# A change to a kernel

A Trainium2 kernel in Tile for eight cores. Each change is traced through the code before it is run; then its result is given, and at the end why.

## The reference

~~~python
import jax, jax.numpy as jnp
from jax import lax
import numpy as np
D_MODEL = 1024
BATCH = 1
SEQ = 2048
DEPTH = 1
D_MIX = D_MODEL
HEAD_DIM = 64
ATTN_WIDTH = D_MIX // 2
ATTN_HEADS = ATTN_WIDTH // HEAD_DIM
CONV_DIM = D_MIX - ATTN_WIDTH
CONV_GROUPS = 8
CONV_K = 3
D_FF = 2816
BLOCK_Q = 128
EPS = 1e-6
N_MOD = 6
IN_SPLITS = (ATTN_WIDTH, 2 * ATTN_WIDTH, 3 * ATTN_WIDTH, 3 * ATTN_WIDTH + ATTN_HEADS,
             3 * ATTN_WIDTH + ATTN_HEADS + CONV_DIM, 3 * ATTN_WIDTH + ATTN_HEADS + 2 * CONV_DIM)
D_IN = 3 * ATTN_WIDTH + ATTN_HEADS + 3 * CONV_DIM
kernel_name = "hymba_fox_shortconv_convffn_adaln"
def rmsnorm(x, g):
    xf = x.astype(jnp.float32)
    xf = xf * lax.rsqrt(jnp.mean(xf * xf, axis=-1, keepdims=True) + EPS)
    return (xf * g.astype(jnp.float32)).astype(x.dtype)
def causal_dwconv(u, w):
    s = u.shape[1]
    up = jnp.pad(u, ((0, 0), (CONV_K - 1, 0), (0, 0)))
    y = w[0] * up[:, 0:s]
    for k in range(1, CONV_K):
        y = y + w[k] * up[:, k:k + s]
    return y
def forgetting_attention(q, k, v, logf):
    b, s, h, dh = q.shape
    fcum = jnp.cumsum(logf, axis=1)
    fcum = jnp.transpose(fcum, (0, 2, 1))
    scale = 1.0 / np.sqrt(dh)
    outs = []
    for i in range(s // BLOCK_Q):
        q0, q1 = i * BLOCK_Q, (i + 1) * BLOCK_Q
        qb = q[:, q0:q1]
        kb = k[:, :q1]
        vb = v[:, :q1]
        logits = jnp.einsum('bqhd,bkhd->bhqk', qb, kb).astype(jnp.float32) * scale
        logits = logits + fcum[:, :, q0:q1, None] - fcum[:, :, None, :q1]
        q_pos = q0 + jnp.arange(BLOCK_Q)
        k_pos = jnp.arange(q1)
        causal = k_pos[None, :] <= q_pos[:, None]
        logits = jnp.where(causal[None, None], logits, -jnp.inf)
        p = jax.nn.softmax(logits, axis=-1).astype(v.dtype)
        outs.append(jnp.einsum('bhqk,bkhd->bqhd', p, vb))
    return jnp.concatenate(outs, axis=1)
def hybrid_layer(x, c_act, w_ada, b_ada, norm1_g, w_in, b_forget, q_norm_g, k_norm_g,
                 conv_mix_w, w_out, norm2_g, w_up, ffn_conv_w, w_down):
    b, s, _ = x.shape
    mod = (c_act @ w_ada + b_ada)[:, None, :]
    sh1, sc1, g1, sh2, sc2, g2 = jnp.split(mod, N_MOD, axis=-1)
    h = rmsnorm(x, norm1_g) * (1 + sc1) + sh1
    proj = h @ w_in
    q, k, v, fg, xin, bg, cg = jnp.split(proj, IN_SPLITS, axis=-1)
    q = rmsnorm(q.reshape(b, s, ATTN_HEADS, HEAD_DIM), q_norm_g)
    k = rmsnorm(k.reshape(b, s, ATTN_HEADS, HEAD_DIM), k_norm_g)
    v = v.reshape(b, s, ATTN_HEADS, HEAD_DIM)
    logf = jax.nn.log_sigmoid((fg + b_forget).astype(jnp.float32))
    attn = forgetting_attention(q, k, v, logf).reshape(b, s, ATTN_WIDTH)
    conv = bg * causal_dwconv(cg * xin, conv_mix_w)
    mixed = jnp.concatenate([attn, conv], axis=-1)
    x = x + g1 * (mixed @ w_out)
    h2 = rmsnorm(x, norm2_g) * (1 + sc2) + sh2
    u = causal_dwconv(h2 @ w_up, ffn_conv_w)
    u_gate, u_val = jnp.split(u, 2, axis=-1)
    y = (jax.nn.silu(u_gate) * u_val) @ w_down
    return x + g2 * y
def setup_float32(seed: int = 0) -> dict:
    key = jax.random.key(0)
    ks = jax.random.split(key, 16)
    f32 = jnp.float32
    nrm = lambda k, shape, std: jax.random.normal(k, shape, f32) * std
    return {
        "x": nrm(ks[0], (BATCH, SEQ, D_MODEL), 1.0),
        "c": nrm(ks[1], (BATCH, D_MODEL), 1.0),
        "w_ada": nrm(ks[2], (DEPTH, D_MODEL, N_MOD * D_MODEL), 0.5 * D_MODEL ** -0.5),
        "b_ada": nrm(ks[3], (DEPTH, N_MOD * D_MODEL), 0.02),
        "norm1_g": 1.0 + nrm(ks[4], (DEPTH, D_MODEL), 0.02),
        "w_in": nrm(ks[5], (DEPTH, D_MODEL, D_IN), D_MODEL ** -0.5),
        "b_forget": jax.random.uniform(ks[6], (DEPTH, ATTN_HEADS), f32, 1.0, 4.0),
        "q_norm_g": 1.0 + nrm(ks[7], (DEPTH, HEAD_DIM), 0.02),
        "k_norm_g": 1.0 + nrm(ks[8], (DEPTH, HEAD_DIM), 0.02),
        "conv_mix_w": nrm(ks[9], (DEPTH, CONV_K, CONV_DIM), CONV_K ** -0.5),
        "w_out": nrm(ks[10], (DEPTH, D_MIX, D_MODEL), D_MIX ** -0.5),
        "norm2_g": 1.0 + nrm(ks[11], (DEPTH, D_MODEL), 0.02),
        "w_up": nrm(ks[12], (DEPTH, D_MODEL, 2 * D_FF), D_MODEL ** -0.5),
        "ffn_conv_w": nrm(ks[13], (DEPTH, CONV_K, 2 * D_FF), CONV_K ** -0.5),
        "w_down": nrm(ks[14], (DEPTH, D_FF, D_MODEL), D_FF ** -0.5),
    }
def reference_float32(x, c, w_ada, b_ada, norm1_g, w_in, b_forget, q_norm_g, k_norm_g,
              conv_mix_w, w_out, norm2_g, w_up, ffn_conv_w, w_down):
    c_act = jax.nn.silu(c)
    for l in range(DEPTH):
        x = hybrid_layer(x, c_act, w_ada[l], b_ada[l], norm1_g[l], w_in[l], b_forget[l],
                         q_norm_g[l], k_norm_g[l], conv_mix_w[l], w_out[l], norm2_g[l],
                         w_up[l], ffn_conv_w[l], w_down[l])
    return x
_drawn_inputs = setup_float32
def setup_float32(seed=0):
    import zlib
    import numpy as np
    out = dict(_drawn_inputs(seed))
    spreads = {}
    factors = {'norm1_g': 6.038,
     'q_norm_g': 200.0,
     'k_norm_g': 200.0,
     'norm2_g': 63.172,
     'b_forget': 57.136}
    for name, (base, spread) in spreads.items():
        noise = np.random.default_rng([zlib.crc32(name.encode()), seed]).standard_normal(out[name].shape)
        drawn = base * np.exp(spread * noise) if base else spread * noise
        out[name] = __import__('jax').numpy.asarray(drawn.astype(out[name].dtype))
    for name, factor in factors.items():
        out[name] = (out[name] * factor).astype(out[name].dtype)
    return out
def setup_inputs():
    return {k: jnp.asarray(v).astype(jnp.bfloat16) for k, v in setup_float32(0).items()}
def reference(**inputs):
    out = reference_float32(**{k: v.astype(jnp.float32) for k, v in inputs.items()})
    return jax.tree.map(lambda v: v.astype(jnp.bfloat16), out)
~~~

## The kernel

This version passes the check below.

~~~python
import numpy as np
import concourse.bass as bass
import concourse.tile as tile
from concourse import mybir
BF = mybir.dt.bfloat16
F32 = mybir.dt.float32
ACT = mybir.ActivationFunctionType
ALU = mybir.AluOpType
AX = mybir.AxisListType
GROUPS = [list(range(8))]
EPS = 1e-6
NEG = -1e30
NF = 22
def input_shard_spec():
    cores = ("core_a", "core_b", "hbm")
    return {"w_ada": (None, None, cores), "b_ada": (None, cores)}
def kernel(tc, ins, outs):
    nc = tc.nc
    V, S, G, PE = nc.vector, nc.scalar, nc.gpsimd, nc.tensor
    pid = nc.partition_id()
    out = outs[0]
    x = ins["x"][0]
    w_in = ins["w_in"][0]
    w_up = ins["w_up"][0]
    w_down = ins["w_down"][0]
    w_out = ins["w_out"][0]
    S.preload_act_table_set("natural_log_exp_and_others")
    with (
        tc.sbuf_pool(name="wts", bufs=1) as wp,
        tc.sbuf_pool(name="keep", bufs=1) as kp,
        tc.psum_pool(name="ps", bufs=2) as pp,
    ):
        NB = [6, 6, 6, 4]
        RO = 73728
        R1 = RO + 16384
        wr = wp.tile([128, 8, 385], BF, name="wr", offset=RO)
        xt = [wp.tile([128, 1024], BF, name=f"xt{p}", offset=RO + 6176 + 2048 * p) for p in range(2)]
        xsend = [wp.tile([128, 8, 128], BF, name=f"xsend{p}", offset=RO + 10272 + 2048 * p) for p in range(2)]
        wada = wp.tile([128, 8, 768], BF, name="wada", offset=R1 + 32768)
        XT = [wp.tile([128, 8, 8, 128], BF, name=f"XT{p}", offset=R1 + 16384 * p) for p in range(2)]
        ident = kp.tile([128, 128], BF, name="ident")
        M1 = kp.tile([128, 128], BF, name="M1")
        M2 = kp.tile([128, 128], BF, name="M2")
        U = kp.tile([128, 128], F32, name="U")
        onesf = kp.tile([128, 128], F32, name="onesf")
        ones = kp.tile([128, 128], BF, name="ones")
        bones = kp.tile([128, 128], BF, name="bones")
        V.memset(ones[:], 1.0)
        V.memset(onesf[:], 1.0)
        V.memset(bones[:], 0.0)
        V.memset(bones[0:64, 0:64], 1.0)
        V.memset(bones[64:128, 64:128], 1.0)
        G.affine_select(out=ident[:], in_=ones[:], pattern=[[-1, 128]], compare_op=ALU.is_equal, fill=0.0, base=0, channel_multiplier=1)
        zb = kp.tile([128, 128], BF, name="zb")
        V.memset(zb[:], 0.0)
        G.affine_select(out=M1[:], in_=zb[:], pattern=[[-1, 128]], compare_op=ALU.is_ge, fill=NEG, base=0, channel_multiplier=1)
        G.affine_select(out=M2[:], in_=zb[:], pattern=[[1, 128]], compare_op=ALU.is_ge, fill=NEG, base=0, channel_multiplier=-1)
        G.affine_select(out=U[:], in_=onesf[:], pattern=[[1, 128]], compare_op=ALU.is_ge, fill=0.0, base=0, channel_multiplier=-1)
        mods = kp.tile([128, 8, 6], F32, name="mods")
        modf = mods[:].rearrange("p r j -> p (r j)")
        xTr = [kp.tile([128, 8, 130], BF, name=f"xTr{p}") for p in range(2)]
        mixs = [kp.tile([128, 8, 130], BF, name=f"mixs{p}") for p in range(2)]
        mixr = [kp.tile([128, 8, 130], BF, name=f"mixr{p}") for p in range(2)]
        hm = kp.tile([128, 1], F32, name="hm")
        n1g = kp.tile([128, 8], BF, name="n1g")
        n2g = kp.tile([128, 8], BF, name="n2g")
        a1 = kp.tile([128, 8], F32, name="a1")
        a2 = kp.tile([128, 8], F32, name="a2")
        fcw = kp.tile([128, 3, 44], BF, name="fcw")
        fcf = kp.tile([128, 3, 44], F32, name="fcf")
        epst = kp.tile([128, 1], F32, name="epst")
        V.memset(epst[:], EPS)
        with tc.sbuf_pool(name="ph1", bufs=1) as p1:
            SC = wp.tile([128, 10, 512], BF, name="SC", offset=49152)
            xh = SC[0:4, 8:10, :].rearrange("p a b -> p (a b)")
            xhat = [SC[:, 4 + 2 * p:6 + 2 * p, :].rearrange("p a b -> p (a b)") for p in range(2)]
            craw = p1.tile([128, 8], BF, name="craw")
            bada = p1.tile([128, 6], BF, name="bada")
            ws = p1.tile([128, 8, 385], BF, name="ws")
            gq = p1.tile([128, 1], BF, name="gq")
            cmw = p1.tile([64, 3], BF, name="cmw")
            bfg = p1.tile([1, 1], BF, name="bfg")
            nc.sync.dma_start(out=craw[:], in_=ins["c"][0].rearrange("(k p) -> p k", p=128))
            nc.sync.dma_start(out=wada[:, 0:4], in_=ins["w_ada"][0].rearrange("(k p) f -> p k f", p=128)[:, 0:4])
            nc.scalar.dma_start(out=xt[0][:], in_=x[bass.ds(pid * 128, 128), :])
            nc.sync.dma_start(out=wada[:, 4:8], in_=ins["w_ada"][0].rearrange("(k p) f -> p k f", p=128)[:, 4:8])
            nc.scalar.dma_start(out=xt[1][:], in_=x[bass.ds(pid * 128 + 1024, 128), :])
            nc.sync.dma_start(out=bada[:], in_=ins["b_ada"][0].rearrange("(j p) -> p j", p=128))
            nc.sync.dma_start(out=n1g[:], in_=ins["norm1_g"][0].rearrange("(k p) -> p k", p=128))
            w3 = w_in.rearrange("(k p) f -> p k f", p=128)
            segs = [(0, 0, 64), (512, 64, 64), (2568, 128, 64), (1544, 192, 64), (1024, 256, 64), (2056, 320, 64)]
            for src, dst, n in segs:
                nc.sync.dma_start(out=wr[:, :, dst:dst + n], in_=w3[:, :, bass.ds(pid * 64 + src, n)])
            nc.sync.dma_start(out=wr[:, :, 384:385], in_=w3[:, :, bass.ds(pid + 1536, 1)])
            for h, nm in ((0, "q_norm_g"), (64, "k_norm_g")):
                nc.sync.dma_start(out=gq[h:h + 64, :], in_=ins[nm][0].rearrange("(p o) -> p o", o=1))
            nc.sync.dma_start(out=bfg[:], in_=ins["b_forget"][0:1, bass.ds(pid, 1)])
            nc.sync.dma_start(out=cmw[:], in_=ins["conv_mix_w"][0].rearrange("t c -> c t")[bass.ds(pid * 64, 64), :])
            nc.sync.dma_start(out=xh[0:2, :], in_=x[bass.ds((pid * 128 + 2046) % 2048, 2), :])
            nc.sync.dma_start(out=xh[2:4, :], in_=x[bass.ds(pid * 128 + 1022, 2), :])
            hmt = nc.inline_tensor(np.concatenate([np.zeros((1, 128)), np.ones((7, 128))]).astype(np.float32), name="hmt")
            nc.sync.dma_start(out=hm[:], in_=hmt[bass.ds(pid, 1), :].rearrange("o p -> p o"))
            nc.sync.dma_start(out=n2g[:], in_=ins["norm2_g"][0].rearrange("(k p) -> p k", p=128))
            nc.sync.dma_start(out=fcw[:], in_=ins["ffn_conv_w"][0].rearrange("t (j p) -> p t j", p=128))
            ce = p1.tile([128, 8], F32, name="ce")
            cact = p1.tile([128, 8], BF, name="cact")
            S.activation(out=ce[:], in_=craw[:], func=ACT.Exp, scale=-1.0)
            V.tensor_scalar(out=ce[:], in0=ce[:], scalar1=1.0, scalar2=None, op0=ALU.add)
            V.reciprocal(ce[:], ce[:])
            V.tensor_tensor(out=cact[:], in0=ce[:], in1=craw[:], op=ALU.mult)
            for p in range(2):
                sq = SC[:, 2 * p:2 * p + 2, :].rearrange("p a b -> p (a b)")
                ss = p1.tile([128, 1], F32, name="ss", bufs=2)
                S.activation(out=sq, in_=xt[p][:], func=ACT.Square, accum_out=ss[:])
                S.activation(out=ss[:], in_=ss[:], func=ACT.Ln, scale=1.0 / 1024, bias=epst[:])
                S.activation(out=ss[:], in_=ss[:], func=ACT.Exp, scale=-0.5)
                V.tensor_scalar(out=xhat[p], in0=xt[p][:], scalar1=ss[:], scalar2=None, op0=ALU.mult)
                pt = pp.tile([128, 1024], BF, name="pt", tag="m", bufs=2)
                for k in range(8):
                    PE.transpose(pt[:, k * 128:k * 128 + 128], xhat[p][:, k * 128:k * 128 + 128], ident[:])
                xs2 = xsend[p][:].rearrange("p k f -> p (k f)")
                V.tensor_copy(xs2[:, 0:512], pt[:, 0:512])
                S.activation(out=xs2[:, 512:1024], in_=pt[:, 512:1024], func=ACT.Copy)
                with tc.collective(replica_groups=GROUPS, shared_outs=[XT[p][:]], sems=1) as cc:
                    inc = cc.remote_dma_broadcast_einops(XT[p][:], xsend[p][:], remote_sem=cc.sems[0], repeat="R p k f -> S p R k f")
                    cc.wait_inc(cc.sems[0], inc, acquire=[XT[p][:]])
                if p == 0:
                    pm = pp.tile([128, 512], F32, name="pm", tag="m", bufs=2)
                    for j in range(6):
                        for k in range(8):
                            PE.matmul(pm[:, j:j + 1], wada[:, k, j * 128:j * 128 + 128], cact[:, k:k + 1], start=(k == 0), stop=(k == 7))
                    modl = p1.tile([128, 6], F32, name="modl")
                    V.tensor_tensor(out=modl[:], in0=pm[:, 0:6], in1=bada[:], op=ALU.add)
                    with tc.collective(replica_groups=GROUPS, shared_outs=[mods[:]], sems=1) as cc:
                        inc = cc.remote_dma_broadcast_einops(mods[:], modl[:], remote_sem=cc.sems[0], repeat="R p j -> S p R j")
                        cc.wait_inc(cc.sems[0], inc, acquire=[mods[:]])
            wub = [wp.tile([128, 8, 2, 768], BF, name=f"wub{b}", offset=24576 * b) for b in range(3)]
            wu4 = w_up.rearrange("(k p) (h f) -> p k h f", p=128, h=2)
            for b in range(3):
                for h in range(2):
                    for q in range(2):
                        G.tensor_copy(wub[b][0:1, 4 * q, h, 0:1], XT[1][0:1, 0, 0, 0:1])
                        nc.sync.dma_start(out=wub[b][:, 4 * q:4 * q + 4, h], in_=wu4[:, 4 * q:4 * q + 4, h, 768 * b:768 * b + 768])
            V.scalar_tensor_tensor(out=a1[:], in0=modf[:, 8:16], scalar=1.0, in1=n1g[:], op0=ALU.add, op1=ALU.mult)
            V.scalar_tensor_tensor(out=a2[:], in0=modf[:, 32:40], scalar=1.0, in1=n2g[:], op0=ALU.add, op1=ALU.mult)
            sh1 = p1.tile([128, 8], BF, name="sh1")
            V.tensor_copy(sh1[:], modf[:, 0:8])
            V.tensor_copy(fcf[:], fcw[:])
            for k in range(8):
                V.tensor_scalar(out=ws[:, k], in0=wr[:, k], scalar1=a1[:, k:k + 1], scalar2=None, op0=ALU.mult)
            pb = pp.tile([128, 512], F32, name="pb", tag="m", bufs=2)
            for m in range(2):
                for k in range(8):
                    PE.matmul(pb[:, m:m + 1], wr[:, k, m * 128:m * 128 + 128], sh1[:, k:k + 1], start=(k == 0), stop=(k == 7))
            bias = p1.tile([128, 2], F32, name="bias")
            V.tensor_copy(bias[:], pb[:, 0:2])
            pb2 = pp.tile([128, 512], F32, name="pb2", tag="m", bufs=2)
            for k in range(8):
                PE.matmul(pb2[0:1, 0:129], sh1[:, k:k + 1], wr[:, k, 256:385], start=(k == 0), stop=(k == 7))
            brow = p1.tile([1, 129], F32, name="brow")
            V.tensor_copy(brow[:], pb2[0:1, 0:129])
            V.tensor_tensor(out=brow[:, 128:129], in0=brow[:, 128:129], in1=bfg[:], op=ALU.add)
            pb3 = pp.tile([128, 512], F32, name="pb3", tag="m", bufs=2)
            PE.matmul(pb3[:, 0:129], onesf[0:1, :], brow[:], start=True, stop=True)
            biasr = p1.tile([128, 129], F32, name="biasr")
            V.tensor_copy(biasr[:], pb3[:, 0:129])
            gqf = p1.tile([128, 1], F32, name="gqf")
            V.tensor_scalar(out=gqf[0:64], in0=gq[0:64], scalar1=0.125, scalar2=None, op0=ALU.mult)
            V.tensor_copy(gqf[64:128], gq[64:128])
            cmf = p1.tile([64, 3], F32, name="cmf")
            V.tensor_copy(cmf[:], cmw[:])
            for p in range(2):
                ptr = pp.tile([128, 1024], BF, name="ptr", tag="m", bufs=2)
                for k in range(8):
                    PE.transpose(ptr[:, k * 128:k * 128 + 128], xt[p][:, k * 128:k * 128 + 128], ident[:])
                V.tensor_copy(xTr[p][:, :, 2:130], ptr[:].rearrange("p (k f) -> p k f", k=8))
            pth = pp.tile([128, 8, 4], BF, name="pth", tag="m", bufs=2)
            for k in range(8):
                PE.transpose(pth[:, k, :], xh[:, k * 128:k * 128 + 128], ident[0:4, 0:4])
            wout = wp.tile([128, 8, 1024], BF, name="wout", offset=RO)
            for half in range(2):
                nc.sync.dma_start(
                    out=wout[64 * half:64 * half + 64],
                    in_=w_out[512 * half:512 * half + 512, :].rearrange("(r p) f -> p r f", p=64),
                )
            for p in range(2):
                V.tensor_copy(xTr[p][:, :, 0:2], pth[:, :, 2 * p:2 * p + 2])
            QA = p1.tile([128, 2048], BF, name="QA")
            KA = p1.tile([128, 2048], BF, name="KA")
            VB = p1.tile([128, 16, 132], BF, name="VB")
            PR = p1.tile([64, 2050], BF, name="PR")
            FG = p1.tile([128, 16], F32, name="FG")
            PF = p1.tile([128, 17], F32, name="PF")
            G.memset(QA[64:128, :], 0.0)
            G.memset(KA[64:128, :], 0.0)
            G.memset(KA[64:67, :], 1.0)
            G.memset(QA[96:99, :], 1.0)
            G.memset(VB[:, :, 64:66], 1.0)
            G.memset(PR[:, 0:2], 0.0)
            G.memset(PF[:, 0:1], 0.0)
            G.memset(mixs[0][:, 0, 0:2], 0.0)
            def split(src, n, name, terms):
                sp = p1.tile([128, n, terms], BF, name="sp" + name, bufs=4)
                V.tensor_copy(sp[:, :, 0], src)
                if terms == 2:
                    V.tensor_tensor(out=sp[:, :, 1], in0=src, in1=sp[:, :, 0], op=ALU.subtract)
                    return sp
                r = p1.tile([128, n], F32, name="r" + name, bufs=2)
                V.tensor_tensor(out=r[:], in0=src, in1=sp[:, :, 0], op=ALU.subtract)
                V.tensor_copy(sp[:, :, 1], r[:])
                V.tensor_tensor(out=sp[:, :, 2], in0=r[:], in1=sp[:, :, 1], op=ALU.subtract)
                return sp
            def rows(sp, n, terms, dst):
                pr = pp.tile([128, 512], F32, name="prow", tag="m", bufs=2)
                for t in range(n):
                    PE.matmul(pr[0:terms, t * 128:t * 128 + 128], sp[:, t, :], ident[:], start=True, stop=True)
                S.activation(out=dst, in_=pr[0:terms, 0:128 * n], func=ACT.Copy)
            def proj(c):
                p, s0 = c // 2, 4 * (c % 2)
                cols = slice(512 * c, 512 * c + 512)
                pq = pp.tile([128, 512], F32, name="pq", tag="a", bufs=2)
                for k in range(8):
                    PE.matmul(pq[:], ws[:, k, 0:128], XT[p][:, s0:s0 + 4, k, :], start=(k == 0), stop=(k == 7))
                qs = p1.tile([128, 512], F32, name="qs", bufs=2)
                sq = p1.tile([128, 512], BF, name="qsq", bufs=2)
                S.activation(out=sq[:], in_=pq[:], func=ACT.Square, bias=bias[:, 0:1])
                S.activation(out=qs[:], in_=pq[:], func=ACT.Identity, bias=bias[:, 0:1])
                pss = pp.tile([128, 512], F32, name="pss", tag="m", bufs=2)
                PE.matmul(pss[:], bones[:], sq[:], start=True, stop=True)
                rq = p1.tile([128, 512], F32, name="rq", bufs=2)
                S.activation(out=rq[:], in_=pss[:], func=ACT.Ln, scale=1.0 / 64, bias=epst[:])
                S.activation(out=rq[:], in_=rq[:], func=ACT.Exp, scale=-0.5)
                V.scalar_tensor_tensor(out=QA[0:64, cols], in0=qs[0:64], scalar=gqf[0:64], in1=rq[0:64], op0=ALU.mult, op1=ALU.mult)
                V.scalar_tensor_tensor(out=KA[0:64, cols], in0=qs[64:128], scalar=gqf[64:128], in1=rq[64:128], op0=ALU.mult, op1=ALU.mult)
                pc = pp.tile([128, 512], F32, name="pc", tag="a", bufs=2)
                for k in range(8):
                    PE.matmul(pc[:], ws[:, k, 128:256], XT[p][:, s0:s0 + 4, k, :], start=(k == 0), stop=(k == 7))
                cgs = p1.tile([64, 512], BF, name="cgs", bufs=2)
                S.activation(out=cgs[:], in_=pc[0:64], func=ACT.Identity, bias=bias[0:64, 1:2])
                V.scalar_tensor_tensor(out=PR[:, 512 * c + 2:512 * c + 514], in0=pc[64:128], scalar=bias[64:128, 1:2], in1=cgs[:], op0=ALU.add, op1=ALU.mult)
                pbg = pp.tile([64, 512], BF, name="pbg", tag="m", bufs=2)
                for t in range(4):
                    i = 4 * c + t
                    pv = pp.tile([128, 512], F32, name="pv", tag="a", bufs=2)
                    for k in range(8):
                        PE.matmul(pv[:, 0:129], XT[p][:, s0 + t, k, :], ws[:, k, 256:385], start=(k == 0), stop=(k == 7))
                    V.tensor_tensor(
                        out=VB[:, i, :].rearrange("p (a b) -> p a b", a=2)[:, :, 0:64],
                        in0=pv[:, 0:128].rearrange("p (a b) -> p a b", a=2),
                        in1=biasr[:, 0:128].rearrange("p (a b) -> p a b", a=2),
                        op=ALU.add,
                    )
                    V.tensor_tensor(out=FG[:, i:i + 1], in0=pv[:, 128:129], in1=biasr[:, 128:129], op=ALU.add)
                    PE.transpose(pbg[:, t * 128:t * 128 + 128], VB[:, i, 66:130], ident[:])
                t1 = p1.tile([64, 512], F32, name="t1", bufs=1)
                G.tensor_scalar(out=t1[:], in0=PR[:, 512 * c:512 * c + 512], scalar1=cmf[:, 0:1], scalar2=None, op0=ALU.mult)
                V.scalar_tensor_tensor(out=t1[:], in0=PR[:, 512 * c + 1:512 * c + 513], scalar=cmf[:, 1:2], in1=t1[:], op0=ALU.mult, op1=ALU.add)
                V.scalar_tensor_tensor(out=t1[:], in0=PR[:, 512 * c + 2:512 * c + 514], scalar=cmf[:, 2:3], in1=t1[:], op0=ALU.mult, op1=ALU.add)
                V.tensor_tensor(
                    out=mixs[p][64:128, s0:s0 + 4, 2:130],
                    in0=pbg[:].rearrange("p (t f) -> p t f", t=4),
                    in1=t1[:].rearrange("p (t f) -> p t f", t=4),
                    op=ALU.mult,
                )
                z = FG[:, 4 * c:4 * c + 4]
                az = p1.tile([128, 4], F32, name="az", bufs=2)
                lf = p1.tile([128, 4], F32, name="lf", bufs=2)
                V.scalar_tensor_tensor(out=az[:], in0=z, scalar=-1.0, in1=z, op0=ALU.mult, op1=ALU.max)
                S.activation(out=az[:], in_=az[:], func=ACT.Exp, scale=-1.0)
                S.activation(out=az[:], in_=az[:], func=ACT.Ln, bias=1.0)
                V.scalar_tensor_tensor(out=lf[:], in0=z, scalar=0.0, in1=az[:], op0=ALU.min, op1=ALU.subtract)
                V.tensor_tensor_scan(out=PF[:, 4 * c + 1:4 * c + 5], data0=onesf[:, 0:4], data1=lf[:], initial=PF[:, 4 * c:4 * c + 1], op0=ALU.mult, op1=ALU.add)
                pf = pp.tile([128, 512], F32, name="pf", tag="m", bufs=2)
                PE.matmul(pf[:, 0:4], U[:], lf[:], start=True, stop=False)
                PE.matmul(pf[:, 0:4], onesf[:], PF[:, 4 * c:4 * c + 4], start=False, stop=True)
                nfc = p1.tile([128, 4], F32, name="nfc", bufs=2)
                V.tensor_scalar(out=nfc[:], in0=pf[:, 0:4], scalar1=-1.0, scalar2=None, op0=ALU.mult)
                rows(split(nfc[:], 4, "f", 3), 4, 3, KA[96:99, cols])
            PTs = {}
            def a1_(i):
                n = (i + 1) * 128
                nch = (n + 511) // 512
                mx = p1.tile([128, 4], F32, name="mx", bufs=4)
                nm = p1.tile([128, 1], F32, name="nm", bufs=4)
                for ch in range(nch):
                    w = min(512, n - 512 * ch)
                    last = ch == nch - 1
                    pS = pp.tile([128, 512], F32, name="pS", tag="s", bufs=3)
                    PE.matmul(pS[:, 0:w], QA[:, i * 128:i * 128 + 128], KA[:, 512 * ch:512 * ch + w], start=True, stop=not last)
                    if last:
                        PE.matmul(pS[:, w - 128:w], ident[:], M1[:], start=False, stop=True)
                    if nch == 1:
                        V.tensor_reduce(out=nm[:], in_=pS[:, 0:w], axis=AX.X, op=ALU.max, negate=True)
                    else:
                        V.reduce_max(mx[:, ch:ch + 1], pS[:, 0:w], axis=AX.X)
                if nch > 1:
                    V.tensor_reduce(out=nm[:], in_=mx[:, 0:nch], axis=AX.X, op=ALU.max, negate=True)
                rows(split(nm[:], 1, "m", 2), 1, 2, QA[64:66, i * 128:i * 128 + 128])
            def a2_(i):
                PT = p1.tile([128, 16, 128], BF, name="PTt", bufs=3)
                PTs[i] = PT
                for j0 in range(0, i + 1, 4):
                    n = min(4, i + 1 - j0)
                    pT = pp.tile([128, 512], F32, name="pT", tag="s", bufs=3)
                    for jj in range(n):
                        j = j0 + jj
                        PE.matmul(pT[:, jj * 128:jj * 128 + 128], KA[:, j * 128:j * 128 + 128], QA[:, i * 128:i * 128 + 128], start=True, stop=(j < i))
                        if j == i:
                            PE.matmul(pT[:, jj * 128:jj * 128 + 128], ident[:], M2[:], start=False, stop=True)
                    S.activation(out=PT[:, j0:j0 + n, :], in_=pT[:, 0:128 * n].rearrange("p (a b) -> p a b", b=128), func=ACT.Exp)
            def a3_(i):
                p, s = i // 8, i % 8
                PT = PTs.pop(i)
                po = pp.tile([128, 65], F32, name="po", tag="o", bufs=1)
                for j in range(i + 1):
                    PE.matmul(po[:], PT[:, j], VB[:, j, 0:65], start=(j == 0), stop=(j == i))
                rc = p1.tile([128, 1], F32, name="rc", bufs=2)
                at = p1.tile([128, 64], BF, name="at", bufs=2)
                V.reciprocal(rc[:], po[:, 64:65])
                V.tensor_scalar(out=at[:], in0=po[:, 0:64], scalar1=rc[:], scalar2=None, op0=ALU.mult)
                pa = pp.tile([64, 128], BF, name="pa", tag="m", bufs=2)
                PE.transpose(pa[:], at[:], ident[:])
                S.activation(out=mixs[p][0:64, s, 2:130], in_=pa[:], func=ACT.Copy)
                if i < 15:
                    i2 = i + 1
                    G.tensor_copy(mixs[i2 // 8][:, i2 % 8, 0:2], mixs[p][:, s, 128:130])
            def attn(lo, hi):
                for i in range(lo, hi + 2):
                    if i < hi:
                        a1_(i)
                    if lo <= i - 1 < hi:
                        a2_(i - 1)
                    if lo <= i - 2:
                        a3_(i - 2)
            def exchange(p):
                with tc.collective(replica_groups=GROUPS, shared_outs=[mixr[p][:]], sems=1) as cc:
                    inc = cc.remote_dma_broadcast_einops(mixr[p][:], mixs[p][:], remote_sem=cc.sems[0], rearrange="R p S f -> S p R f")
                    cc.wait_inc(cc.sems[0], inc, acquire=[mixr[p][:]])
            proj(0)
            proj(1)
            attn(0, 4)
            proj(2)
            attn(4, 8)
            exchange(0)
            proj(3)
            attn(8, 16)
            exchange(1)
        wd = [
            wp.tile([128, 8, 1024], BF, name="wd0", offset=R1),
            wp.tile([128, 8, 1024], BF, name="wd1", offset=R1 + 16384),
            wp.tile([128, 6, 1024], BF, name="wd2", offset=R1 + 32768),
        ]
        wd3 = w_down.rearrange("(j p) f -> p j f", p=128)
        for b in (2, 0, 1):
            n = 8 if b < 2 else 6
            for h in range(2):
                lo, hi = h * n // 2, (h + 1) * n // 2
                nc.sync.dma_start(out=wd[b][:, lo:hi], in_=wd3[:, 8 * b + lo:8 * b + hi])
        with tc.sbuf_pool(name="ph2", bufs=1, reuse_waits="tile") as p2:
            wub.append(p2.tile([128, 8, 2, 512], BF, name="wub3"))
            for h in range(2):
                G.tensor_copy(wub[3][0:1, 0, h, 0:1], mixr[1][0:1, 0, 0:1])
                nc.sync.dma_start(out=wub[3][:, :, h], in_=wu4[:, :, h, 2304:2816])
            X1, H2 = [None, None], [None, None]
            def head(p):
                x1 = p2.tile([128, 8, 130], F32, name="x1", bufs=2)
                sq = p2.tile([128, 8, 130], BF, name="sq2", bufs=1)
                for m in range(8):
                    pw = pp.tile([128, 130], F32, name="pw", tag="a", bufs=2)
                    for r in range(8):
                        PE.matmul(pw[:], wout[:, r, m * 128:m * 128 + 128], mixr[p][:, r, :], start=(r == 0), stop=(r == 7))
                    V.scalar_tensor_tensor(out=x1[:, m], in0=pw[:], scalar=modf[:, 16 + m:17 + m], in1=xTr[p][:, m], op0=ALU.mult, op1=ALU.add)
                    S.activation(out=sq[:, m], in_=x1[:, m], func=ACT.Square)
                pn = pp.tile([128, 130], F32, name="pn", tag="m", bufs=2)
                for m in range(8):
                    PE.matmul(pn[:], ones[:], sq[:, m], start=(m == 0), stop=(m == 7))
                r2 = p2.tile([128, 130], F32, name="r2", bufs=2)
                S.activation(out=r2[:], in_=pn[:], func=ACT.Ln, scale=1.0 / 1024, bias=epst[:])
                S.activation(out=r2[:], in_=r2[:], func=ACT.Exp, scale=-0.5)
                h2 = p2.tile([128, 8, 130], BF, name="h2", bufs=2)
                for m in range(8):
                    th = p2.tile([128, 130], F32, name="th", bufs=3)
                    V.scalar_tensor_tensor(out=th[:], in0=x1[:, m], scalar=a2[:, m:m + 1], in1=r2[:], op0=ALU.mult, op1=ALU.mult)
                    S.activation(out=h2[:, m], in_=th[:], func=ACT.Identity, bias=modf[:, 24 + m:25 + m])
                if p == 0:
                    V.tensor_scalar(out=h2[:, :, 0:2], in0=h2[:, :, 0:2], scalar1=hm[:], scalar2=None, op0=ALU.mult)
                X1[p], H2[p] = x1, h2
            head(0)
            for p in range(2):
                h2 = H2[p]
                gt = p2.tile([128, NF, 128], BF, name="gt", bufs=2)
                for j in range(NF):
                    if p == 0 and j == 3:
                        head(1)
                    us = []
                    for half in range(2):
                        f = j + NF * half
                        pu = pp.tile([128, 130], F32, name="pu", tag="a" if half else "s", bufs=2 if half else 3)
                        for k in range(8):
                            PE.matmul(pu[:], wub[j // 6][:, k, half, (j % 6) * 128:(j % 6) * 128 + 128], h2[:, k, :], start=(k == 0), stop=(k == 7))
                        u = p2.tile([128, 128], F32, name=f"u{half}", bufs=2)
                        S.activation(out=u[:], in_=pu[:, 0:128], func=ACT.Copy, scale=fcf[:, 0, f:f + 1])
                        V.scalar_tensor_tensor(out=u[:], in0=pu[:, 1:129], scalar=fcf[:, 1, f:f + 1], in1=u[:], op0=ALU.mult, op1=ALU.add)
                        V.scalar_tensor_tensor(out=u[:], in0=pu[:, 2:130], scalar=fcf[:, 2, f:f + 1], in1=u[:], op0=ALU.mult, op1=ALU.add)
                        us.append(u)
                    sg = p2.tile([128, 128], F32, name="sg", bufs=2)
                    S.activation(out=sg[:], in_=us[0][:], func=ACT.Silu)
                    G.tensor_tensor(out=gt[:, j], in0=sg[:], in1=us[1][:], op=ALU.mult)
                x1 = X1[p]
                O = p2.tile([128, 1024], BF, name="O", bufs=2)
                for q in range(4):
                    for m in (2 * q, 2 * q + 1):
                        py = pp.tile([128, 128], F32, name="py", tag="s", bufs=3)
                        for j in range(NF):
                            PE.matmul(py[:], wd[j // 8][:, j % 8, m * 128:m * 128 + 128], gt[:, j], start=(j == 0), stop=(j == NF - 1))
                        oT = p2.tile([128, 128], BF, name="oT", bufs=2)
                        V.scalar_tensor_tensor(out=oT[:], in0=py[:], scalar=modf[:, 40 + m:41 + m], in1=x1[:, m, 2:130], op0=ALU.mult, op1=ALU.add)
                        pot = pp.tile([128, 128], BF, name="pot", tag="m", bufs=2)
                        PE.transpose(pot[:], oT[:], ident[:])
                        V.tensor_copy(O[:, m * 128:m * 128 + 128], pot[:])
                    OR = p2.tile([128, 8, 256], BF, name="OR", bufs=2)
                    with tc.collective(replica_groups=GROUPS, shared_outs=[OR[:]], sems=1) as cc:
                        inc = cc.remote_dma_broadcast_einops(OR[:], O[:, 256 * q:256 * q + 256], remote_sem=cc.sems[0], repeat="R p f -> S p R f")
                        cc.wait_inc(cc.sems[0], inc, acquire=[OR[:]])
                    nc.sync.dma_start(
                        out=out[0, 1024 * p:1024 * p + 1024, 256 * q:256 * q + 256].rearrange("(r t) f -> t r f", t=128),
                        in_=OR[:],
                    )
~~~

## The check

Each version is built for the chip and then run in the instruction-level simulator with its race detector on. The run must end, and the outputs must be finite and agree with the reference within bounds. A version can fail by a data race, a semaphore race, a deadlock, NaN or inf, wrong values, a read of memory that it has not written, or a refusal by the build. The simulator fills memory that was never written with NaN and refuses most reads of bytes that still belong to an earlier tile. Tile gives a tile its slot at its first write; tiles of one tag take their slots in the order in which the code first writes them, while other ready work may be reordered; a deadlock over slots is found when the kernel is built.

## Change 1, to the kernel above

~~~diff
--- before.py
+++ after.py
@@ -39,7 +39,7 @@
         wada = wp.tile([128, 8, 768], BF, name="wada", offset=R1 + 32768)
         XT = [wp.tile([128, 8, 8, 128], BF, name=f"XT{p}", offset=R1 + 16384 * p) for p in range(2)]
         ident = kp.tile([128, 128], BF, name="ident")
-        M1 = kp.tile([128, 128], BF, name="M1")
+        M1 = kp.tile([128, 512], F32, name="M1")
         M2 = kp.tile([128, 128], BF, name="M2")
         U = kp.tile([128, 128], F32, name="U")
         onesf = kp.tile([128, 128], F32, name="onesf")
@@ -51,10 +51,10 @@
         V.memset(bones[0:64, 0:64], 1.0)
         V.memset(bones[64:128, 64:128], 1.0)
         G.affine_select(out=ident[:], in_=ones[:], pattern=[[-1, 128]], compare_op=ALU.is_equal, fill=0.0, base=0, channel_multiplier=1)
-        zb = kp.tile([128, 128], BF, name="zb")
-        V.memset(zb[:], 0.0)
-        G.affine_select(out=M1[:], in_=zb[:], pattern=[[-1, 128]], compare_op=ALU.is_ge, fill=NEG, base=0, channel_multiplier=1)
-        G.affine_select(out=M2[:], in_=zb[:], pattern=[[1, 128]], compare_op=ALU.is_ge, fill=NEG, base=0, channel_multiplier=-1)
+        V.memset(M1[:], 0.0)
+        V.memset(M2[:], 0.0)
+        G.affine_select(out=M2[:], in_=M2[:], pattern=[[1, 128]], compare_op=ALU.is_ge, fill=NEG, base=0, channel_multiplier=-1)
+        G.affine_select(out=M1[:, 384:512], in_=M1[:, 384:512], pattern=[[-1, 128]], compare_op=ALU.is_ge, fill=NEG, base=0, channel_multiplier=1)
         G.affine_select(out=U[:], in_=onesf[:], pattern=[[1, 128]], compare_op=ALU.is_ge, fill=0.0, base=0, channel_multiplier=-1)
         mods = kp.tile([128, 8, 6], F32, name="mods")
         modf = mods[:].rearrange("p r j -> p (r j)")
@@ -66,7 +66,6 @@
         n2g = kp.tile([128, 8], BF, name="n2g")
         a1 = kp.tile([128, 8], F32, name="a1")
         a2 = kp.tile([128, 8], F32, name="a2")
-        fcw = kp.tile([128, 3, 44], BF, name="fcw")
         fcf = kp.tile([128, 3, 44], F32, name="fcf")
         epst = kp.tile([128, 1], F32, name="epst")
         V.memset(epst[:], EPS)
@@ -80,11 +79,11 @@
             gq = p1.tile([128, 1], BF, name="gq")
             cmw = p1.tile([64, 3], BF, name="cmw")
             bfg = p1.tile([1, 1], BF, name="bfg")
+            wa3 = ins["w_ada"][0].rearrange("(k p) f -> p k f", p=128)
+            nc.scalar.dma_start(out=xt[0][:], in_=x[bass.ds(pid * 128, 128), :])
             nc.sync.dma_start(out=craw[:], in_=ins["c"][0].rearrange("(k p) -> p k", p=128))
-            nc.sync.dma_start(out=wada[:, 0:4], in_=ins["w_ada"][0].rearrange("(k p) f -> p k f", p=128)[:, 0:4])
-            nc.scalar.dma_start(out=xt[0][:], in_=x[bass.ds(pid * 128, 128), :])
-            nc.sync.dma_start(out=wada[:, 4:8], in_=ins["w_ada"][0].rearrange("(k p) f -> p k f", p=128)[:, 4:8])
-            nc.scalar.dma_start(out=xt[1][:], in_=x[bass.ds(pid * 128 + 1024, 128), :])
+            for k0, k1 in ((0, 2), (2, 5), (5, 8)):
+                nc.sync.dma_start(out=wada[:, k0:k1], in_=wa3[:, k0:k1])
             nc.sync.dma_start(out=bada[:], in_=ins["b_ada"][0].rearrange("(j p) -> p j", p=128))
             nc.sync.dma_start(out=n1g[:], in_=ins["norm1_g"][0].rearrange("(k p) -> p k", p=128))
             w3 = w_in.rearrange("(k p) f -> p k f", p=128)
@@ -92,6 +91,7 @@
             for src, dst, n in segs:
                 nc.sync.dma_start(out=wr[:, :, dst:dst + n], in_=w3[:, :, bass.ds(pid * 64 + src, n)])
             nc.sync.dma_start(out=wr[:, :, 384:385], in_=w3[:, :, bass.ds(pid + 1536, 1)])
+            nc.scalar.dma_start(out=xt[1][:], in_=x[bass.ds(pid * 128 + 1024, 128), :])
             for h, nm in ((0, "q_norm_g"), (64, "k_norm_g")):
                 nc.sync.dma_start(out=gq[h:h + 64, :], in_=ins[nm][0].rearrange("(p o) -> p o", o=1))
             nc.sync.dma_start(out=bfg[:], in_=ins["b_forget"][0:1, bass.ds(pid, 1)])
@@ -101,14 +101,15 @@
             hmt = nc.inline_tensor(np.concatenate([np.zeros((1, 128)), np.ones((7, 128))]).astype(np.float32), name="hmt")
             nc.sync.dma_start(out=hm[:], in_=hmt[bass.ds(pid, 1), :].rearrange("o p -> p o"))
             nc.sync.dma_start(out=n2g[:], in_=ins["norm2_g"][0].rearrange("(k p) -> p k", p=128))
-            nc.sync.dma_start(out=fcw[:], in_=ins["ffn_conv_w"][0].rearrange("t (j p) -> p t j", p=128))
+            fcw = p1.tile([44, 3, 128], BF, name="fcw")
+            nc.sync.dma_start(out=fcw[:], in_=ins["ffn_conv_w"][0].rearrange("t (j p) -> j t p", p=128))
             ce = p1.tile([128, 8], F32, name="ce")
             cact = p1.tile([128, 8], BF, name="cact")
             S.activation(out=ce[:], in_=craw[:], func=ACT.Exp, scale=-1.0)
             V.tensor_scalar(out=ce[:], in0=ce[:], scalar1=1.0, scalar2=None, op0=ALU.add)
             V.reciprocal(ce[:], ce[:])
             V.tensor_tensor(out=cact[:], in0=ce[:], in1=craw[:], op=ALU.mult)
-            for p in range(2):
+            def xprep(p):
                 sq = SC[:, 2 * p:2 * p + 2, :].rearrange("p a b -> p (a b)")
                 ss = p1.tile([128, 1], F32, name="ss", bufs=2)
                 S.activation(out=sq, in_=xt[p][:], func=ACT.Square, accum_out=ss[:])
@@ -121,19 +122,21 @@
                 xs2 = xsend[p][:].rearrange("p k f -> p (k f)")
                 V.tensor_copy(xs2[:, 0:512], pt[:, 0:512])
                 S.activation(out=xs2[:, 512:1024], in_=pt[:, 512:1024], func=ACT.Copy)
-                with tc.collective(replica_groups=GROUPS, shared_outs=[XT[p][:]], sems=1) as cc:
-                    inc = cc.remote_dma_broadcast_einops(XT[p][:], xsend[p][:], remote_sem=cc.sems[0], repeat="R p k f -> S p R k f")
-                    cc.wait_inc(cc.sems[0], inc, acquire=[XT[p][:]])
-                if p == 0:
-                    pm = pp.tile([128, 512], F32, name="pm", tag="m", bufs=2)
-                    for j in range(6):
-                        for k in range(8):
-                            PE.matmul(pm[:, j:j + 1], wada[:, k, j * 128:j * 128 + 128], cact[:, k:k + 1], start=(k == 0), stop=(k == 7))
-                    modl = p1.tile([128, 6], F32, name="modl")
-                    V.tensor_tensor(out=modl[:], in0=pm[:, 0:6], in1=bada[:], op=ALU.add)
-                    with tc.collective(replica_groups=GROUPS, shared_outs=[mods[:]], sems=1) as cc:
-                        inc = cc.remote_dma_broadcast_einops(mods[:], modl[:], remote_sem=cc.sems[0], repeat="R p j -> S p R j")
-                        cc.wait_inc(cc.sems[0], inc, acquire=[mods[:]])
+            modl = p1.tile([128, 6], F32, name="modl")
+            with tc.collective(replica_groups=GROUPS, shared_outs=[XT[0][:], XT[1][:], mods[:]], sems=3) as cc:
+                xprep(0)
+                inc = cc.remote_dma_broadcast_einops(XT[0][:], xsend[0][:], remote_sem=cc.sems[0], repeat="R p k f -> S p R k f")
+                cc.wait_inc(cc.sems[0], inc, acquire=[XT[0][:]])
+                pm = pp.tile([128, 512], F32, name="pm", tag="m", bufs=2)
+                for j in range(6):
+                    for k in range(8):
+                        PE.matmul(pm[:, j:j + 1], wada[:, k, j * 128:j * 128 + 128], cact[:, k:k + 1], start=(k == 0), stop=(k == 7))
+                V.tensor_tensor(out=modl[:], in0=pm[:, 0:6], in1=bada[:], op=ALU.add)
+                inc = cc.remote_dma_broadcast_einops(mods[:], modl[:], remote_sem=cc.sems[1], repeat="R p j -> S p R j")
+                cc.wait_inc(cc.sems[1], inc, acquire=[mods[:]])
+                xprep(1)
+                inc = cc.remote_dma_broadcast_einops(XT[1][:], xsend[1][:], remote_sem=cc.sems[2], repeat="R p k f -> S p R k f")
+                cc.wait_inc(cc.sems[2], inc, acquire=[XT[1][:]])
             wub = [wp.tile([128, 8, 2, 768], BF, name=f"wub{b}", offset=24576 * b) for b in range(3)]
             wu4 = w_up.rearrange("(k p) (h f) -> p k h f", p=128, h=2)
             for b in range(3):
@@ -145,7 +148,6 @@
             V.scalar_tensor_tensor(out=a2[:], in0=modf[:, 32:40], scalar=1.0, in1=n2g[:], op0=ALU.add, op1=ALU.mult)
             sh1 = p1.tile([128, 8], BF, name="sh1")
             V.tensor_copy(sh1[:], modf[:, 0:8])
-            V.tensor_copy(fcf[:], fcw[:])
             for k in range(8):
                 V.tensor_scalar(out=ws[:, k], in0=wr[:, k], scalar1=a1[:, k:k + 1], scalar2=None, op0=ALU.mult)
             pb = pp.tile([128, 512], F32, name="pb", tag="m", bufs=2)
@@ -169,6 +171,10 @@
             V.tensor_copy(gqf[64:128], gq[64:128])
             cmf = p1.tile([64, 3], F32, name="cmf")
             V.tensor_copy(cmf[:], cmw[:])
+            pfc = pp.tile([128, 3, 44], BF, name="pfc", tag="m", bufs=2)
+            for t in range(3):
+                PE.transpose(pfc[:, t, :], fcw[:, t, :], ident[0:44, 0:44])
+            V.tensor_copy(fcf[:], pfc[:])
             for p in range(2):
                 ptr = pp.tile([128, 1024], BF, name="ptr", tag="m", bufs=2)
                 for k in range(8):
@@ -282,19 +288,20 @@
                 nch = (n + 511) // 512
                 mx = p1.tile([128, 4], F32, name="mx", bufs=4)
                 nm = p1.tile([128, 1], F32, name="nm", bufs=4)
+                scr = p1.tile([128, 512], BF, name="scr", bufs=1)
                 for ch in range(nch):
                     w = min(512, n - 512 * ch)
                     last = ch == nch - 1
                     pS = pp.tile([128, 512], F32, name="pS", tag="s", bufs=3)
-                    PE.matmul(pS[:, 0:w], QA[:, i * 128:i * 128 + 128], KA[:, 512 * ch:512 * ch + w], start=True, stop=not last)
+                    PE.matmul(pS[:, 0:w], QA[:, i * 128:i * 128 + 128], KA[:, 512 * ch:512 * ch + w], start=True, stop=True)
                     if last:
-                        PE.matmul(pS[:, w - 128:w], ident[:], M1[:], start=False, stop=True)
-                    if nch == 1:
-                        V.tensor_reduce(out=nm[:], in_=pS[:, 0:w], axis=AX.X, op=ALU.max, negate=True)
+                        V.tensor_tensor_reduce(
+                            out=scr[:, 0:w], in0=pS[:, 0:w], in1=M1[:, 512 - w:512], scale=1.0, scalar=3 * NEG,
+                            op0=ALU.add, op1=ALU.max, accum_out=mx[:, ch:ch + 1],
+                        )
                     else:
                         V.reduce_max(mx[:, ch:ch + 1], pS[:, 0:w], axis=AX.X)
-                if nch > 1:
-                    V.tensor_reduce(out=nm[:], in_=mx[:, 0:nch], axis=AX.X, op=ALU.max, negate=True)
+                V.tensor_reduce(out=nm[:], in_=mx[:, 0:nch], axis=AX.X, op=ALU.max, negate=True)
                 rows(split(nm[:], 1, "m", 2), 1, 2, QA[64:66, i * 128:i * 128 + 128])
             def a2_(i):
                 PT = p1.tile([128, 16, 128], BF, name="PTt", bufs=3)
@@ -407,6 +414,9 @@
                     S.activation(out=sg[:], in_=us[0][:], func=ACT.Silu)
                     G.tensor_tensor(out=gt[:, j], in0=sg[:], in1=us[1][:], op=ALU.mult)
                 x1 = X1[p]
+                OR = wp.tile([128, 8, 1024], BF, name=f"OR{p}", offset=RO if p == 0 else 0)
+                ccx = tc.collective(replica_groups=GROUPS, shared_outs=[OR[:]], sems=4, stream=f"o{p}")
+                cc = ccx.__enter__()
                 O = p2.tile([128, 1024], BF, name="O", bufs=2)
                 for q in range(4):
                     for m in (2 * q, 2 * q + 1):
@@ -418,11 +428,11 @@
                         pot = pp.tile([128, 128], BF, name="pot", tag="m", bufs=2)
                         PE.transpose(pot[:], oT[:], ident[:])
                         V.tensor_copy(O[:, m * 128:m * 128 + 128], pot[:])
-                    OR = p2.tile([128, 8, 256], BF, name="OR", bufs=2)
-                    with tc.collective(replica_groups=GROUPS, shared_outs=[OR[:]], sems=1) as cc:
-                        inc = cc.remote_dma_broadcast_einops(OR[:], O[:, 256 * q:256 * q + 256], remote_sem=cc.sems[0], repeat="R p f -> S p R f")
-                        cc.wait_inc(cc.sems[0], inc, acquire=[OR[:]])
+                    oc = OR[:, :, 256 * q:256 * q + 256]
+                    inc = cc.remote_dma_broadcast_einops(oc, O[:, 256 * q:256 * q + 256], remote_sem=cc.sems[q], repeat="R p f -> S p R f")
+                    cc.wait_inc(cc.sems[q], inc, acquire=[oc])
                     nc.sync.dma_start(
                         out=out[0, 1024 * p:1024 * p + 1024, 256 * q:256 * q + 256].rearrange("(r t) f -> t r f", t=128),
-                        in_=OR[:],
+                        in_=oc,
                     )
+                ccx.__exit__(None, None, None)
~~~

### Trace

1. The hunks, in order.
 - `M1` becomes F32 `[128, 512]`. `zb` goes, and `M1` and `M2` are memset and selected in place.
 - The kept `fcw` goes. A `[44, 3, 128]` `fcw` is made in `p1`, with a new DMA layout.
 - The `wada` DMAs are cut at k = 0, 2, 5, 8, and the `xt[0]` and `xt[1]` loads move in issue order.
 - `xprep(p)` replaces the loop. One collective with `sems=3` covers `XT[0]`, `mods` and `XT[1]`.
 - `fcf` is filled through three PE transposes into `pfc`, tag "m".
 - In `a1_`, the mask matmul goes. `tensor_tensor_reduce` with `scr` and `M1` takes the last chunk.
 - `OR` moves to `wp` at `RO` (p = 0) or 0 (p = 1). One collective with four semaphores per `p` has streams `o0` and `o1`.

2. Masks. `V.memset(M1[:], 0.0)` writes all 512 columns before `affine_select` rewrites 384:512 with `pattern=[[-1, 128]]`, multiplier 1. The value p - f >= 0 keeps 0 and otherwise gives -1e30, so keys after the query are masked. `M2` is the transposed form. Each in-place select has equal input and output bytes, both in SBUF, so GpSimd is legal. `zb` has no other reader.

3. Loads. The three `wada` slices cover 0:2, 2:5 and 5:8, so all eight k are written before `pm` reads them. `xt[1]` is issued later but traced ahead of `xprep(1)`, and Tile orders that read by dependency. Nothing is lost by the move.

4. `fcw`. The source `t (j p) -> j t p` with p = 128 gives 44 partitions, 3 by 128, which matches the tile. Each transpose has input `[44, 128]`, identity `[44, 44]` and output `[128, 44]`. Output starts are 0, 88 and 176 bytes, all multiples of 4, with even runs of 44. The Trainium skill, PSUM page, says a 2-byte transpose writes pairs as aligned words, and such runs land right. Such a transpose overwrites and never adds, so these three in one bank do no harm. `fcf[p, t, j]` then holds the weight at channel 128j + p, the same indexing as before. Its first reader is in phase 2.

5. The merged collective. Can a wait be met by a foreign increment? `XT[0]` uses `sems[0]`, `mods` `sems[1]`, `XT[1]` `sems[2]`, with one broadcast and one wait each. The three outputs are named in `shared_outs`, and nothing local touches them before entry. Each wait acquires its own output, so later reads of `modf`, `XT[0]` and `XT[1]` follow their own arrivals.

6. Can slots block inside it? Tag "m" has two slots: `pt` of p = 0, `pm`, then `pt` of p = 1 in the first's slot. That first `pt` is freed by the two copies into `xsend[0]`, which need no remote data. `ss` has two slots for two trips. A core waiting on `sems[0]` needs peers' sends, whose data depend only on their own x. No cycle shows in these lines.

7. The maximum. For i = 0, n = 128, w = 128 and the operand is `M1[:, 384:512]`, the triangle alone. For i = 5, n = 768: chunk 0 goes through `reduce_max`, chunk 1 has w = 256 and `M1[:, 256:512]`, zeros then the triangle over keys 640:768. For i = 15, chunk 3 has w = 512 and the triangle covers 1920:2048. Columns 0 to nch - 1 of `mx` are written before the negated reduction, the single-column case included.

8. Is the new instruction legal? One input is in PSUM and one in SBUF, within the PSUM page's limit of one PSUM tensor input. `scr` is BF16 but in SBUF and never read. `accum_out` is F32, the operation is max, and -3e30 fits fp32.

9. Could BF16 `scr` coarsen the maximum? Gains of about 200 on q and k make logits of tens of thousands or more, so a BF16 maximum could be off by hundreds and `exp` would overflow. The Trainium skill states that VectorE computes in fp32 internally, and the accumulator here goes to an F32 `mx`. The narrowing belongs to the separate element output. The skill does not detail this instruction's accumulator, so a small risk remains. `QA[64:66]` is still zero when `a1_` of a block reads it, as `rows` for that block comes after.

10. `scr` has one slot, written by VectorE and read by nobody. Removing the mask matmul makes `start=True, stop=True` a complete group. `pS` keeps its three slots.

11. Space. `wp` ends at 135168. The `kp` tiles come to 17504 bytes. The `p1` tiles, `scr` 1024 and `fcw` 768 included, come to about 53920. The sum is 206592 of the about 212,800 usable per partition, leaving about 6200. Phase 2 drops two `OR` slots of 4096 each.

12. `OR` for p = 0 is 8·1024·2 = 16384 bytes at 73728, ending at 90112, exactly `wout`'s span. Who still reads `wout`? `head(1)` is called at j = 3 of p = 0, ahead of the entry. `shared_outs=[OR[:]]` therefore takes bytes whose last reader is already traced, and the peers' writes depend on that entry. `wd[0]` starts at 90112 and is untouched.

13. `OR` for p = 1 lies at 0 to 16384, inside `wub[0]` (0 to 24576). `wub[0]` serves j = 0 to 5; all 22 trips of p = 1 are traced before the entry. A fast core may enter while a slow peer still multiplies with `wub[0]`; the peer's own entry is what offers its bytes, so its readers close this.

14. The four sends of a `p`: q = 0 writes columns 0:256 and raises `sems[0]`; q = 3 writes 768:1024 and raises `sems[3]`. The columns are disjoint, each wait acquires just `oc`, and the output DMA reads just `oc`. `O` has two slots for two values of p, so no send source is overwritten. `o0` and `o1` keep the two collectives apart; both are entered and exited in the same order on all cores. Slots "s" and "m" inside are freed by local VectorE work.

15. Weighing. No certain fault appears. The riskiest new access is the remote write into `OR` over `wout`, closed by `shared_outs` at an entry after `head(1)`. The accumulator precision and the manually entered streams are the remaining doubts. The forecast is a pass.

Verdict before the run: it passes the check (chance of passing: 77 in 100).

### Result

The version passed the check.

## Why change 1 passed

A near version produced NaN or inf:

~~~text
concourse.bass_interp.WorkerFailure: Worker process crashed during simulation: 1 (exit code 1), 2 (exit code 1), 3 (exit code 1), 4 (exit code 1), 5 (exit code 1), 6 (exit code 1), 7 (exit code 1), 8 (exit code 1)
Worker 1 raised bass_rust.NonfiniteError: dt.float32@pT_663_set:[[512, 128], [1, 128]]_acted has 484 nonfinite elements, 2.9541015625%
(The other workers' errors are in this exception's `raised`, and on stderr.)
~~~

From that version to this one:

~~~diff
--- before.py
+++ after.py
@@ -41,4 +41,5 @@
         ident = kp.tile([128, 128], BF, name="ident")
         M1 = kp.tile([128, 512], F32, name="M1")
+        M2 = kp.tile([128, 128], BF, name="M2")
         U = kp.tile([128, 128], F32, name="U")
         onesf = kp.tile([128, 128], F32, name="onesf")
@@ -52,4 +53,6 @@
         G.affine_select(out=ident[:], in_=ones[:], pattern=[[-1, 128]], compare_op=ALU.is_equal, fill=0.0, base=0, channel_multiplier=1)
         V.memset(M1[:], 0.0)
+        V.memset(M2[:], 0.0)
+        G.affine_select(out=M2[:], in_=M2[:], pattern=[[1, 128]], compare_op=ALU.is_ge, fill=NEG, base=0, channel_multiplier=-1)
         G.affine_select(out=M1[:, 384:512], in_=M1[:, 384:512], pattern=[[-1, 128]], compare_op=ALU.is_ge, fill=NEG, base=0, channel_multiplier=1)
         G.affine_select(out=U[:], in_=onesf[:], pattern=[[1, 128]], compare_op=ALU.is_ge, fill=0.0, base=0, channel_multiplier=-1)
@@ -309,7 +312,8 @@
                     for jj in range(n):
                         j = j0 + jj
-                        PE.matmul(pT[:, jj * 128:jj * 128 + 128], KA[:, j * 128:j * 128 + 128], QA[:, i * 128:i * 128 + 128], start=True, stop=True)
+                        PE.matmul(pT[:, jj * 128:jj * 128 + 128], KA[:, j * 128:j * 128 + 128], QA[:, i * 128:i * 128 + 128], start=True, stop=(j < i))
+                        if j == i:
+                            PE.matmul(pT[:, jj * 128:jj * 128 + 128], ident[:], M2[:], start=False, stop=True)
                     S.activation(out=PT[:, j0:j0 + n, :], in_=pT[:, 0:128 * n].rearrange("p (a b) -> p a b", b=128), func=ACT.Exp)
-                G.affine_select(out=PT[:, i, :], in_=PT[:, i, :], pattern=[[1, 128]], compare_op=ALU.is_ge, fill=0.0, base=0, channel_multiplier=-1)
             def a3_(i):
                 p, s = i // 8, i % 8
~~~

The place most likely to break was causal masking around `exp`. `a1_` now takes the row maximum with the mask added by `tensor_tensor_reduce` from `M1`, so the maximum covers only keys at or before the query. `a2_` recomputes the logits into `pT`, with the negated row maximum of `QA[64:66]` added, and exponentiates them. A masked key may exceed that causal maximum by a large amount, since `setup_float32` multiplies both `q_norm_g` and `k_norm_g` by 200, and `exp` then overflows.

What keeps it finite is the retained `PE.matmul(pT[:, jj * 128:jj * 128 + 128], ident[:], M2[:], start=False, stop=True)`, which adds -1e30 to the masked keys before `S.activation(... func=ACT.Exp)`.

The near version had no `M2`. It exponentiated the unmasked diagonal block and zeroed it afterwards with `G.affine_select` on `PT[:, i, :]`. Its message names the activated `pT` with 484 nonfinite elements; 2.954% of 16384 is 484, so the view is 128 by 128, one block. The bad values arise at the `exp`, ahead of the select. The rule comes from the code and the message: a mask inside the maximum should also precede the exponential when masked logits can far exceed the causal maximum.

The wide-range maximum survives too: `accum_out` goes to F32 `mx`, and BF16 `scr` is never read.

The trace in hindsight. The forecast was right. No single step decided it: step 7 settled the maximum, but the trace never set the masked maximum against the retained `M2` matmul in `a2_`, where the near version broke. Step 15 put the riskiest access at "the remote write into `OR` over `wout`". Step 5's "nothing local touches them before entry" holds: `modf = mods[:].rearrange` only makes a view and accesses nothing.

Step 12's "whose last reader is already traced" holds: `head(1)` runs at j = 3. Step 9 rested partly on a guess about the accumulator, and the pass settles that for the simulator, not for the chip. Steps 5, 12, 13 and 14 rested on how a collective offers its buffers, which the printed code does not show.

To carry over. When a softmax change moves the causal mask into the maximum, check that the logits reaching `exp` are masked as well, because zeroing after `exp` comes too late when masked logits can far exceed the causal maximum.
